# A change to a kernel

A Trainium2 kernel in raw Bass. Each change is traced through the code before it is run; then its result is given, and at the end why.

## The inputs

From the reference program:

~~~python
D_MODEL = 1024
BATCH = 1
SEQ = 256
DEPTH = 1
ATTN_HEADS = 8
ATTN_HEAD_DIM = D_MODEL // ATTN_HEADS
ATTN_WIDTH = ATTN_HEADS * ATTN_HEAD_DIM
MOBA_BLOCK = 256
MOBA_TOPK = 3
MOBA_Q_CHUNK = 32
REL_BUCKETS = 32
REL_MAX_DIST = 1024
SSM_INNER = 2 * D_MODEL
SSM_HEAD_DIM = 64
SSM_HEADS = SSM_INNER // SSM_HEAD_DIM
SSM_GROUPS = 4
SSM_HEADS_PER_GROUP = SSM_HEADS // SSM_GROUPS
SSM_STATE = 128
SSM_CONV = 4
SSM_CHUNK = 256
SSM_CONV_DIM = SSM_INNER + 2 * SSM_GROUPS * SSM_STATE
MEM_LEN = 256
MEM_HEADS = 4
MEM_HEAD_DIM = D_MODEL // MEM_HEADS
MEM_WIDTH = MEM_HEADS * MEM_HEAD_DIM
N_BRANCHES = 3
FFN_HIDDEN = ((8 * D_MODEL // 3 + 255) // 256) * 256
FFN_CONV = 3
NORM_EPS = 1e-6
IN_SIZES = (ATTN_WIDTH, ATTN_WIDTH, ATTN_WIDTH, SSM_INNER, SSM_CONV_DIM, SSM_HEADS, MEM_WIDTH, N_BRANCHES * D_MODEL)
IN_WIDTH = ATTN_WIDTH * 3 + SSM_INNER + SSM_CONV_DIM + SSM_HEADS + MEM_WIDTH + N_BRANCHES * D_MODEL
kernel_name = 'hybrid_moba_ssd_memory_gated_block'
def setup_inputs(seed: int = 0) -> dict:
    key = jax.random.key(seed)
    ks = jax.random.split(key, 24)
    f32 = jnp.float32
    def nrm(k, shape, scale):
        return jax.random.normal(k, shape, f32) * scale
    L = DEPTH
    D = D_MODEL
    F2 = 2 * FFN_HIDDEN
    dt0 = jnp.exp(jax.random.uniform(ks[8], (L, SSM_HEADS), f32, math.log(1e-3), math.log(1e-1)))
    return {
        'x': nrm(ks[0], (BATCH, SEQ, D), 1.0),
        'mem': nrm(ks[1], (BATCH, MEM_LEN, D), 1.0),
        'rel_bias': nrm(ks[2], (REL_BUCKETS, ATTN_HEADS), 0.3),
        'mix_norm_g': 1.0 + nrm(ks[3], (L, D), 0.05),
        'w_in': nrm(ks[4], (L, D, IN_WIDTH), D ** -0.5),
        'b_gate': nrm(ks[5], (L, N_BRANCHES * D), 0.1),
        'ssm_conv_w': nrm(ks[6], (L, SSM_CONV, SSM_CONV_DIM), SSM_CONV ** -0.5),
        'ssm_conv_b': nrm(ks[7], (L, SSM_CONV_DIM), 0.02),
        'ssm_dt_bias': dt0 + jnp.log(-jnp.expm1(-dt0)),
        'ssm_A_log': jnp.log(jax.random.uniform(ks[9], (L, SSM_HEADS), f32, 1.0, 16.0)),
        'ssm_D': 1.0 + nrm(ks[10], (L, SSM_HEADS), 0.1),
        'ssm_norm_g': 1.0 + nrm(ks[11], (L, SSM_INNER), 0.05),
        'mem_norm_g': 1.0 + nrm(ks[12], (L, D), 0.05),
        'w_mem_kv': nrm(ks[13], (L, D, 2 * MEM_WIDTH), D ** -0.5),
        'w_br_attn': nrm(ks[14], (L, ATTN_WIDTH, D), ATTN_WIDTH ** -0.5),
        'w_br_ssm': nrm(ks[15], (L, SSM_INNER, D), SSM_INNER ** -0.5),
        'w_br_mem': nrm(ks[16], (L, MEM_WIDTH, D), MEM_WIDTH ** -0.5),
        'w_out': nrm(ks[17], (L, D, D), D ** -0.5),
        'ffn_norm_g': 1.0 + nrm(ks[18], (L, D), 0.05),
        'w_ffn_up': nrm(ks[19], (L, D, F2), D ** -0.5),
        'ffn_conv_w': nrm(ks[20], (L, FFN_CONV, F2), FFN_CONV ** -0.5),
        'ffn_conv_b': nrm(ks[21], (L, F2), 0.02),
        'w_ffn_down': nrm(ks[22], (L, FFN_HIDDEN, D), FFN_HIDDEN ** -0.5),
        'final_norm_g': 1.0 + nrm(ks[23], (D,), 0.05),
    }
def setup_inputs(seed=0):
    import zlib
    import numpy as np
    out = dict(_drawn_inputs(seed))
    spreads = {}
    factors = {'b_gate': 2.681,
     'ssm_conv_b': 12.764,
     'mem_norm_g': 8.0,
     'ffn_conv_b': 11.756,
     'rel_bias': 7.014,
     'ssm_D': 4.634,
     'ssm_norm_g': 7.461,
     'ffn_norm_g': 4.865}
    for name, (base, spread) in spreads.items():
        noise = np.random.default_rng([zlib.crc32(name.encode()), seed]).standard_normal(out[name].shape)
        drawn = base * np.exp(spread * noise) if base else spread * noise
        out[name] = __import__('jax').numpy.asarray(drawn.astype(out[name].dtype))
    for name, factor in factors.items():
        out[name] = (out[name] * factor).astype(out[name].dtype)
    return out
~~~

## The kernel

This version passes the check below. Parts that the changes do not touch are left out, as marked.

~~~python
import numpy as np
import concourse.bass as bass
from concourse import mybir
F32 = mybir.dt.float32
F32R = mybir.dt.float32r
ALU = mybir.AluOpType
ACT = mybir.ActivationFunctionType
AX = mybir.AxisListType.X
P = 128
KB = 1024
EPS = 1e-6
MASKED = -1e30
D = 1024
T = 256
NT = T // P
KT = D // P
HEADS, DH = 8, 128
BUCKETS, MAX_DIST = 32, 1024
SSM = 2 * D
SHD = 64
SHEADS = SSM // SHD
GROUPS, STATE = 4, 128
HPG = SHEADS // GROUPS
GC = SSM // GROUPS
# ... lines 25 to 27 left out
MHEADS, MDH = 4, 256
# ... lines 29 to 32 left out
QC, KC, VC = 0, D, 2 * D
# ... lines 34 to 37 left out
DTC = CC + GROUPS * STATE
QMC = DTC + SHEADS
GATEC = QMC + D
# ... lines 41 to 46 stand in the diff
DT_STEPS = 19
def constants():
    p, c = np.arange(P)[:, None], np.arange(P)[None, :]
    upper = (c >= p).astype(np.float32)
    ones = np.ones((P, P), np.float32)
# ... lines 52 to 54 left out
    half = BUCKETS // 2
# ... lines 56 to 63 left out
def build(nc, x, mem, rel_bias, mix_norm_g, w_in, b_gate, ssm_conv_w, ssm_conv_b, ssm_dt_bias, ssm_A_log, ssm_D,
# ... lines 65 to 67 left out
    def place(name, at, shape, dtype=F32):
        return nc.alloc_sbuf_tensor_at(name, [P, *shape], dtype, offset=base + int(at * KB))
    w_raw = place("w_raw", 0, [SLOTS, CHUNK])
    w_hi = place("w_hi", 24, [SLOTS, CHUNK], F32R)
    w_lo = place("w_lo", 48, [SLOTS, CHUNK], F32R)
    tok_hi = place("tok_hi", 72, [KT, T], F32R)
    tok_lo = place("tok_lo", 80, [KT, T], F32R)
    sq = place("square_c", 88, [5 * P])
    ident, tri_wide, ones = sq[:, 0:P], sq[:, P:3 * P], sq[:, 4 * P:5 * P]
# ... lines 77 to 94 left out
    group_rstd = place("group_rstd", 99.71875, [NT * GROUPS])
    soft = place("soft", 97.375, [4, 4])
    msoft = place("msoft", 97.4375, [4, NT])
    R = 100
# ... lines 99 to 105 left out
    om_hi = place("om_hi", R + 8, [KT, T], F32R)
    om_lo = place("om_lo", R + 108, [KT, T], F32R)
    os_hi = place("os_hi", R + 24, [2 * KT, T], F32R)
    os_lo = place("os_lo", R + 40, [2 * KT, T], F32R)
    mg_hi = place("mg_hi", R + 24, [KT, T], F32R)
    mg_lo = place("mg_lo", R + 32, [KT, T], F32R)
    oa_hi = place("oa_hi", R + 56, [KT, T], F32R)
    oa_lo = place("oa_lo", R + 64, [KT, T], F32R)
    me_hi = place("me_hi", R + 72, [KT, T], F32R)
    me_lo = place("me_lo", R + 80, [KT, T], F32R)
# ... lines 116 to 138 left out
    sq_g = place("sq_g", R + 111, [GROUPS, T])
    cb = place("cb", R + 115, [3 * P])
    bias_t = place("bias_t", R + 24, [HEADS, 3 * P])
    mem_nat = place("mem_nat", R + 36, [NT, D])
    junk_m = place("junk_m", R + 48, [NT, D])
    prob = place("prob", R + 99, [2, 3 * P])
# ... lines 145 to 158 stand in the diff
    o_tmp = place("o_tmp", R + 116.5, [GT, T])
# ... lines 160 to 165 left out
    h_nat = place("h_nat", R + 100, [NT, D])
# ... lines 167 to 180 left out
    ps = nc.alloc_psum_tensor("ps", [P, 8, 512], F32)
# ... lines 182 to 184 left out
    sem = nc.alloc_semaphore
    loaded, hi_ready, lo_ready, gemm_done, bank_free = (
        [sem(f"{n}{s}") for s in range(SLOTS)] for n in ("loaded", "hi_ready", "lo_ready", "gemm_done", "bank_free"))
# ... lines 188 to 192 left out
    zeros_set, pow_set, skip_row = sem("zeros_set"), sem("pow_set"), sem("skip_row")
# ... lines 194 to 208 left out
    s_mm, s_biased, s_max, s_neg, p_exp, p_rec, p_norm, p_turned, pt_ready, o_mm, oa_hi_s, oa_lo_s = map(
        sem, ("s_mm", "s_biased", "s_max", "s_neg", "p_exp", "p_rec", "p_norm", "p_turned", "pt_ready", "o_mm",
              "oa_hi_s", "oa_lo_s"))
    norm_step, os_hi_s, os_lo_s = map(sem, ("norm_step", "os_hi_s", "os_lo_s"))
    m_in, m_sumsq, m_var, m_rstd, m_scaled, m_turned, m_hi, m_lo = map(
        sem, ("m_in", "m_sumsq", "m_var", "m_rstd", "m_scaled", "m_turned", "m_hi", "m_lo"))
    ms_mm, ms_max, ms_neg, mp_exp, mp_rec, mp_norm, mp_turned, mo_mm, om_hi_s, om_lo_s = map(
        sem, ("ms_mm", "ms_max", "ms_neg", "mp_exp", "mp_rec", "mp_norm", "mp_turned", "mo_mm", "om_hi_s", "om_lo_s"))
    qm_hi_s, km_hi_s, vm_hi_s, mpt_hi_s, mpt_ready = map(
# ... lines 218 to 223 stand in the diff
    pads_zero, conv_begun, f_step, g_tanh, g_silu, hid_done, hid_hi_s, hid_lo_s = map(
        sem, ("pads_zero", "conv_begun", "f_step", "g_tanh", "g_silu", "hid_done", "hid_hi_s", "hid_lo_s"))
    down_done, y_added, y_sumsq, y_var, y_rstd, y_scaled, y_out = map(
        sem, ("down_done", "y_added", "y_sumsq", "y_var", "y_rstd", "y_scaled", "y_out"))
    def load(sp, r, s, w, col):
        sp.wait_ge(lo_ready[s], r + 1)
        src = w[:, bass.ds(col, CW)].rearrange("(k p) n -> p k n", p=P)
        dst = w_raw[:, s, :].rearrange("p (k n) -> p k n", k=KT)
        for half in (slice(KT // 2, KT), slice(0, KT // 2)):
            sp.dma_start(dst[:, half, :], src[:, half, :]).then_inc(loaded[s], 16)
    def load_bc(sp, r, g):
        sp.wait_ge(lo_ready[0], r + 1)
        dst = w_raw[:, 0, :].rearrange("p (k n) -> p k n", k=KT)
# ... lines 237 to 242 stand in the diff
        dst = w_raw[:, s, :].rearrange("p (k n) -> p k n", k=2)
        for k in range(2):
            sp.dma_start(dst[:, k, :], src[:, k, :]).then_inc(loaded[s], 16)
    def split_hi(act, r, s, first=False):
# ... lines 247 to 250 left out
    def split_lo(dve, r, s):
        dve.wait_ge(hi_ready[s], r + 1)
        dve.tensor_tensor(w_lo[:, s, :], w_raw[:, s, :], w_hi[:, s, :].bitcast(F32),
                          ALU.subtract).then_inc(lo_ready[s], 1)
    def gemm_cols(pe, r, s, hi, lo, k0=0, banks=None, free=None, start=True, stop=True, tiles=None, between=None):
        pe.wait_ge(lo_ready[s], r + 2)
        for b in [s] if free is None else free:
            pe.wait_ge(bank_free[b], r + 1)
        for j in range(2):
            o = ps[:, s, j * T:(j + 1) * T] if banks is None else ps[:, banks[j], 0:T]
            mm = cols_part(pe, s, j, range(KT), o, hi, lo, k0, start, stop, None if j else tiles)
# ... lines 262 to 291 stand in the diff
                cut, w = slice(t * P, (t + 1) * P), slice(k * D + half * 512, k * D + half * 512 + 512)
                mm = three(pe, ps[:, 4 + 2 * t + half, :], (hi[:, k, cut], lo[:, k, cut]),
                           (w_hi[:, s, w], w_lo[:, s, w]), False, False, skip_group_check=True)
# ... lines 295 to 297 left out
    def open_bank(pe, b):
        z = zero_s[:].bitcast(mybir.dt.bfloat16)
        pe.matmul(ps[:, b, :].rearrange("p (a n) -> p a n", n=P), z, z.unsqueeze(1).to_broadcast([P, 4, P]),
                  start=True, stop=False, skip_group_check=True)
    def turn(pe, src, k, t, bank):
        o = (k % 2) * T + t * P
        return pe.transpose(ps[:, bank, o:o + P], src[:, t, k * P:(k + 1) * P], ident)
    def part_of(w, j):
        return w[:, 0, :].rearrange("p (k n) -> p k n", k=KT)[:, :, j * P:(j + 1) * P]
# ... lines 307 to 313 stand in the diff
        return v.rearrange("(a d) -> a d", a=1).to_broadcast([P, n])
# ... lines 315 to 323 left out
    with nc.Block() as block:
        @block.sync
        def _(sp):
# ... lines 327 to 394 left out
            for c0, at, n in ((0, LAG, P), (P, LAG - P, T)):
# ... lines 396 to 410 stand in the diff
                load(sp, RD + i, 2, wi, GATEC + CW * i)
            sp.wait_ge(os_lo_s, GROUPS)
            sp.wait_ge(om_lo_s, 4)
            sp.dma_start(h_nat[:], x_tiles).then_inc(x_again, 16)
            with sp.Fori(0, 4) as i:
# ... lines 416 to 426 stand in the diff
                r = f + (RG - 1)
                load(sp, r, 0, w_ffn_up[0], CW * f)
# ... lines 429 to 437 left out
        def _(pe):
# ... lines 439 to 512 left out
                rest_of_group(g)
# ... lines 514 to 543 stand in the diff
                    for t in range(NT):
                        mm = turn(pe, mem_nat, k, t, mem_bank(j))
                mm.then_inc(m_turned, 1)
            pe.wait_ge(v_ready, GROUPS)
# ... lines 548 to 561 stand in the diff
                pe.wait_ge(bank_free[1], RC + 2 + i)
                for t in range(NT):
                    for d in range(2):
                        cut = slice(t * P, (t + 1) * P)
# ... lines 566 to 568 left out
            def turn_mem_probs(n):
                pe.wait_ge(mp_norm, 2 * n)
                for m in range(2):
                    for t in range(NT):
                        mm = pe.transpose(ps[:, 4, m * T + t * P:m * T + (t + 1) * P], mprob[:, t, m * P:(m + 1) * P],
# ... lines 574 to 599 stand in the diff
                for t in range(NT):
                    n = t * GROUPS + g
                    o = (g % 2) * T + t * P
# ... lines 603 to 620 stand in the diff
            mem_attend(4)
            gemm_cols(pe, RD, 2, tok_hi, tok_lo)
# ... lines 623 to 627 left out
            pe.wait_ge(oa_lo_s, 4)
            pe.wait_ge(om_lo_s, 4)
            with pe.Fori(0, 4) as i:
                r = RE + i
# ... lines 632 to 676 stand in the diff
                        mm = pe.matmul(ps[:, 3, t * P:(t + 1) * P], stat[:, 4 + t:5 + t].to_broadcast([P, P]), ident,
# ... lines 678 to 694 left out
        def _(act):
# ... lines 696 to 767 left out
            def squares(n):
                act.wait_ge(v_ready, n)
                act.wait_ge(sq_step, 2 * n - 2)
                act.activation(sq_v[:], v_ssm[:, bass.ds(GT * n - GT, GT), :], ACT.Square).then_inc(squared, 1)
# ... lines 772 to 783 stand in the diff
                if first:
                    act.wait_ge(m_in, 16)
# ... lines 786 to 796 stand in the diff
                    for t in range(NT):
                        part = prob[:, a, 0:P] if t == 0 else prob[:, a, P:3 * P]
                        n = 2 * t + a
                        act.activation(part, part, ACT.Exp, bias=soft[:, 1, n:n + 1],
                                       accum_out=soft[:, 2, n:n + 1]).then_inc(p_exp, 1)
            heads(0, first=True)
            def mem_high(j):
                act.wait_ge(m_turned, j + 1)
                for k in (2 * j, 2 * j + 1):
                    act.activation(me_hi[:, k, :], ps[:, mem_bank(j), (k % 2) * T:(k % 2 + 1) * T], ACT.Copy,
                                   scale=cols_gate[:, 6 * KT + k:6 * KT + k + 1]).then_inc(m_hi, 1)
# ... lines 808 to 825 stand in the diff
                act.wait_ge(gemm_done[1], r + 1)
# ... lines 827 to 862 stand in the diff
            ssm_columns(0, first=True)
            with act.Fori(1, 4) as i:
                ssm_columns(i)
            with act.Fori(0, 4) as i:
# ... lines 867 to 872 left out
                act.activation(mg_hi[:, bass.ds(2 * i, 2), :], e_sum[:], ACT.Copy).then_inc(mg_hi_s, 1)
                split_hi(act, r + 1, 2)
            def h_high(c):
# ... lines 876 to 890 stand in the diff
            split_hi(act, RG, 0)
            def ffn(f, sa, ra, sb, rb, after_gate, after_up, last, first=False, final=False):
                for n, (s, r, pad, conv, tile) in enumerate(((sa, ra, pad_g, conv_g, 0), (sb, rb, pad_u, conv_u, FT))):
                    act.wait_ge(bank_free[s], r + 2)
# ... lines 895 to 923 left out
        def _(dve):
# ... lines 925 to 1081 left out
            def mem_low(j):
                dve.wait_ge(m_hi, 2 * j + 2)
                for k in (2 * j, 2 * j + 1):
# ... lines 1085 to 1098 stand in the diff
                    for t in range(NT):
                        dve.wait_ge(m_rstd, t + 1)
                        dve.tensor_scalar(mem_nat[:, t, :], mem_nat[:, t, :], stat[:, 2 + t:3 + t], None,
# ... lines 1102 to 1112 stand in the diff
                dve.wait_ge(s_biased, i + 1)
                dve.tensor_reduce(soft[:, 0, 0:2], prob[:, :, 0:P], AX, ALU.max).then_inc(s_max, 1)
                dve.tensor_reduce(soft[:, 0, 2:4], prob[:, :, P:3 * P], AX, ALU.max).then_inc(s_max, 1)
                dve.wait_ge(s_max, 2 * i + 2)
                dve.tensor_scalar(soft[:, 1, :], soft[:, 0, :], -1.0, None, ALU.mult).then_inc(s_neg, 1)
                dve.wait_ge(p_exp, 4 * i + 4)
                dve.reciprocal(soft[:, 3, :], soft[:, 2, :]).then_inc(p_rec, 1)
                dve.wait_ge(p_rec, i + 1)
                for a in range(2):
                    for t in range(NT):
                        part = prob[:, a, 0:P] if t == 0 else prob[:, a, P:3 * P]
                        dve.tensor_scalar(part, part, soft[:, 3, 2 * t + a:2 * t + a + 1], None,
# ... lines 1125 to 1164 stand in the diff
                                             rstd_g[:, bass.ds(i, 1), :].squeeze(1), ALU.mult,
                                             ALU.mult).then_inc(norm_step, 1)
                dve.wait_ge(os_hi_s, i + 1)
# ... lines 1168 to 1174 stand in the diff
                dve.tensor_scalar(msoft[:, 1, :], msoft[:, 0, :], -(MDH ** -0.5), None, ALU.mult).then_inc(ms_neg, 1)
# ... lines 1176 to 1178 left out
                for t in range(NT):
                    dve.tensor_scalar(mprob[:, t, :], mprob[:, t, :], msoft[:, 3, t:t + 1], None,
# ... lines 1181 to 1192 stand in the diff
                    tile = bass.ds(2 * i + j, 1)
                    dve.tensor_tensor(merged[:, tile, :], ps[:, j:j + 1, 0:T], g1[:, tile, :],
# ... lines 1195 to 1203 stand in the diff
            ssm_columns(0, first=True)
            with dve.Fori(1, 4) as i:
                ssm_columns(i)
            dve.wait_ge(g0_ready, 4)
            with dve.Fori(0, 4) as i:
# ... lines 1209 to 1220 left out
                dve.tensor_tensor(e_mem[:], halves(2), e_gate[:], ALU.mult).then_inc(bank_free[2], 1)
                dve.wait_ge(bank_free[2], r + 2)
                dve.tensor_tensor(e_sum[:], e_attn[:], e_mem[:], ALU.add).then_inc(e_summed, 1)
                dve.wait_ge(mg_hi_s, i + 1)
# ... lines 1225 to 1254 stand in the diff
            dve.wait_ge(rstd_b_ready, 1)
# ... lines 1256 to 1347 left out
~~~

## The check

Each version is built for the chip and then run in the instruction-level simulator with its race detector on. The run must end, and the outputs must be finite and agree with the reference within bounds. A version can fail by a data race, a semaphore race, a deadlock, NaN or inf, wrong values, a read of memory that it has not written, or a refusal by the build. The simulator fills memory that was never written with NaN and refuses most reads of bytes that still belong to an earlier tile.

## Change 1, to the kernel above

~~~diff
--- before.py
+++ after.py
@@ -41,6 +41,9 @@
 SLOTS = 3
 CW = 256
 CHUNK = KT * CW
+RW = 2 * CW
+HK = KT // 2
+V_BANKS, OUT_BANKS, H_BANKS = (2, 5), ((0, 3), (6, 7)), (4, 5, 0, 3)
 LAG = 2 * P - 1
 BIAS_W = 3 * P
 RA, RB, RC, RD, RE, RF, RG = 0, 8, 12, 16, 20, 24, 26
@@ -145,14 +148,14 @@
     prob_t = place("prob_t", R + 48, [2, 3 * P])
     k_t = place("k_t", R + 116.5, [2, T])
     q_t = place("q_t", R + 118.5, [2, T])
-    v_t = place("v_t", R + 120.5, [NT, 2 * DH])
+    v_t = place("v_t", R + 44, [NT, RW])
     qm_hi = place("qm_hi", R + 88, [2, T], F32R)
     qm_lo = place("qm_lo", R + 102, [2, T], F32R)
     km_hi = place("km_hi", R + 90, [2, T], F32R)
     km_lo = place("km_lo", R + 104, [2, T], F32R)
-    vm_hi = place("vm_hi", R + 92, [NT, MDH], F32R)
-    vm_lo = place("vm_lo", R + 120.5, [NT, MDH], F32R)
-    mprob = place("mprob", R + 94, [NT, T])
+    vm_hi = place("vm_hi", R + 92, [NT, RW], F32R)
+    vm_lo = place("vm_lo", R + 111, [NT, RW], F32R)
+    mprob = place("mprob", R + 108, [NT, T])
     mprob_hi = place("mprob_hi", R + 96, [NT, T], F32R)
     mprob_lo = place("mprob_lo", R + 106, [NT, T], F32R)
     rstd_g = place("rstd_g", R + 98, [GROUPS, T])
@@ -218,6 +221,7 @@
         sem, ("qm_hi_s", "km_hi_s", "vm_hi_s", "mpt_hi_s", "mpt_ready"))
     g0_ready, e_step, e_summed, mg_hi_s, mg_lo_s = map(
         sem, ("g0_ready", "e_step", "e_summed", "mg_hi_s", "mg_lo_s"))
+    out_done, h_added = sem("out_done"), sem("h_added")
     x_again, late_gain, h_sumsq, h_var, h_rstd, h_spread, rstd_b_ready, h_turned, h_hi, h_lo = map(
         sem, ("x_again", "late_gain", "h_sumsq", "h_var", "h_rstd", "h_spread", "rstd_b_ready", "h_turned", "h_hi",
               "h_lo"))
@@ -237,6 +241,13 @@
         for j, col in enumerate((BC, CC)):
             src = w_in[0][:, bass.ds(col + STATE * g, STATE)].rearrange("(k p) n -> p k n", p=P)
             sp.dma_start(dst[:, :, j * P:(j + 1) * P], src).then_inc(loaded[0], 16)
+    def load_wide(sp, r, s, w, n):
+        sp.wait_ge(lo_ready[s], r + 1)
+        half, kh = n
+        src = w[kh * HK * P:(kh + 1) * HK * P, half:half + RW].rearrange("(k p) n -> p k n", p=P)
+        dst = w_raw[:, s, :].rearrange("p (k n) -> p k n", k=HK)
+        for part in (slice(0, HK // 2), slice(HK // 2, HK)):
+            sp.dma_start(dst[:, part, :], src[:, part, :]).then_inc(loaded[s], 16)
     def load_down(sp, r, s, f):
         sp.wait_ge(lo_ready[s], r + 1)
         src = w_ffn_down[0][bass.ds(2 * P * f, 2 * P), :].rearrange("(k p) n -> p k n", p=P)
@@ -262,30 +273,31 @@
             if between is not None and j == 0:
                 between()
         mm.then_inc(gemm_done[s], 1)
-    def cols_part(pe, s, j, ks, o, hi, lo, k0=0, start=True, stop=True, tiles=None):
+    def cols_part(pe, s, j, ks, o, hi, lo, k0=0, start=True, stop=True, tiles=None, **kw):
         for k in ks:
             if tiles is not None:
                 pe.wait_ge(tiles[0], k // tiles[1] + 1)
             w = slice(k * CW + j * P, k * CW + (j + 1) * P)
             mm = three(pe, o, (w_hi[:, s, w], w_lo[:, s, w]), (hi[:, k0 + k, :], lo[:, k0 + k, :]),
-                       start and k == ks[0], stop and k == ks[-1])
+                       start and k == ks[0], stop and k == ks[-1], **kw)
         return mm
     def three(pe, o, a, b, start, stop, **kw):
         pe.matmul(o, a[0], b[0], start=start, stop=False, **kw)
         pe.matmul(o, a[0], b[1], start=False, stop=False, **kw)
         return pe.matmul(o, a[1], b[0], start=False, stop=stop, **kw)
-    def rows_part(pe, s, t, ks, hi, lo, start, stop, **kw):
-        for k in ks:
-            cut, w = slice(t * P, (t + 1) * P), slice(k * CW, (k + 1) * CW)
-            mm = three(pe, ps[:, s, t * CW:(t + 1) * CW], (hi[:, k, cut], lo[:, k, cut]),
-                       (w_hi[:, s, w], w_lo[:, s, w]), start and k == ks[0], stop and k == ks[-1], **kw)
+    def wide_part(pe, s, t, kh, bank, hi, lo):
+        for k in range(HK):
+            cut, w = slice(t * P, (t + 1) * P), slice(k * RW, (k + 1) * RW)
+            mm = three(pe, ps[:, bank, :], (hi[:, kh * HK + k, cut], lo[:, kh * HK + k, cut]),
+                       (w_hi[:, s, w], w_lo[:, s, w]), kh == 0 and k == 0, kh == 1 and k == HK - 1)
         return mm
-    def gemm_rows(pe, r, s, hi, lo):
-        pe.wait_ge(lo_ready[s], r + 2)
-        pe.wait_ge(bank_free[s], r + 1)
+    def gemm_wide(pe, r, kh, hi, lo):
+        pe.wait_ge(lo_ready[2], r + 2)
+        if kh == 0:
+            pe.wait_ge(bank_free[2], r + 1)
         for t in range(NT):
-            mm = rows_part(pe, s, t, range(KT), hi, lo, True, True)
-        mm.then_inc(gemm_done[s], 1)
+            mm = wide_part(pe, 2, t, kh, V_BANKS[t], hi, lo)
+        mm.then_inc(gemm_done[2], 1)
     def down_part(pe, s, t, hi, lo, done=None):
         for half in range(2):
             for k in range(2):
@@ -307,7 +319,7 @@
     def halfcols(n):
         return slice(n % 2 * (D // 2), (n % 2 + 1) * (D // 2))
     def mem_bank(j):
-        return (5, 6, 7, 7)[j]
+        return (6, 7, 6, 7)[j]
     def halves(b):
         return ps[:, b, :].rearrange("p (a n) -> p a n", a=2)
     def on_all(v, n):
@@ -396,15 +408,15 @@
                 src = bass.AP(tensor=bias_d.tensor, offset=at, ap=[[BIAS_W - 1, P], [P * BIAS_W, HEADS], [1, n]])
                 sp.dma_start(bias_t[:, :, c0:c0 + n], src).then_inc(bias_in, 16)
             sp.dma_start(mem_nat[:], mem[0].rearrange("(t p) d -> p t d", p=P)).then_inc(m_in, 16)
-            load(sp, RB, 2, wi, VC)
-            with sp.Fori(1, 4) as i:
+            load_wide(sp, RB, 2, wi, (VC, 0))
+            for i in range(1, 4):
                 load(sp, RB + i, 0, wi, KC + CW * i)
                 load(sp, RB + i, 1, wi, QC + CW * i)
-                load(sp, RB + i, 2, wi, VC + CW * i)
-            with sp.Fori(0, 4) as i:
+                load_wide(sp, RB + i, 2, wi, (VC + RW * (i // 2), i % 2))
+            for i in range(4):
                 load(sp, RC + i, 0, wi, QMC + CW * i)
                 load(sp, RC + i, 1, w_mem_kv[0], CW * i)
-                load(sp, RC + i, 2, w_mem_kv[0], D + CW * i)
+                load_wide(sp, RC + i, 2, w_mem_kv[0], (D + RW * (i // 2), i % 2))
             with sp.Fori(0, 4) as i:
                 load(sp, RD + i, 0, w_br_ssm[0, 0:D], CW * i)
                 load(sp, RD + i, 1, w_br_ssm[0, D:2 * D], CW * i)
@@ -416,11 +428,12 @@
                 load(sp, RE + i, 0, w_br_attn[0], CW * i)
                 load(sp, RE + i, 1, wi, GATEC + 2 * D + CW * i)
                 load(sp, RE + i, 2, w_br_mem[0], CW * i)
-            for c in range(3):
-                load(sp, RF, c, w_out[0], CW * c)
+            load_wide(sp, RF, 0, w_out[0], (0, 0))
+            load_wide(sp, RF, 1, w_out[0], (RW, 0))
+            load_wide(sp, RF, 2, w_out[0], (0, 1))
             sp.wait_ge(gemm_done[1], RE)
             sp.dma_start(gain_fin[:], on_all(final_norm_g, D)).then_inc(late_gain, 16)
-            load(sp, RF + 1, 0, w_out[0], CW * 3)
+            load_wide(sp, RF + 1, 0, w_out[0], (RW, 1))
             load(sp, RF + 1, 1, w_ffn_up[0], 0)
             load(sp, RF + 1, 2, w_ffn_up[0], FFN)
             with sp.Fori(1, F_STEPS) as f:
@@ -514,30 +527,31 @@
             def scores(i):
                 pe.wait_ge(bank_free[0], RB + 2 + i)
                 pe.wait_ge(bank_free[1], RB + 2 + i)
+                pe.wait_ge(pt_ready, 2 * i)
                 for a in range(2):
                     pe.matmul(ps[:, 3 + a, 0:P], q_t[:, a, 0:P], k_t[:, a, 0:P], start=True, stop=True)
                     mm = pe.matmul(ps[:, 3 + a, P:3 * P], q_t[:, a, P:T], k_t[:, a, :], start=True, stop=True)
                 mm.then_inc(s_mm, 1)
             def turn_probs(n):
-                pe.wait_ge(m_lo, 4)
                 for a in range(2):
                     pe.wait_ge(p_norm, 4 * n - 2 + 2 * a)
                     for b in range(3):
-                        mm = pe.transpose(ps[:, 5 + a, b * P:(b + 1) * P], prob[:, a, b * P:(b + 1) * P], ident)
+                        mm = pe.transpose(ps[:, 3 + a, b * P:(b + 1) * P], prob[:, a, b * P:(b + 1) * P], ident)
                     mm.then_inc(p_turned, 1)
             def attend(n):
-                pe.wait_ge(bank_free[2], RB + 1 + n)
+                pe.wait_ge(bank_free[2], RB + 3 + 2 * ((n - 1) // 2))
                 pe.wait_ge(pt_ready, 2 * n)
                 for a in range(2):
-                    pe.matmul(ps[:, 7, a * T:(a + 1) * T], v_t[:, 0, a * DH:(a + 1) * DH], prob_t[:, a, 0:T],
+                    at = (n - 1) % 2 * 2 * DH + a * DH
+                    pe.matmul(ps[:, 7, a * T:(a + 1) * T], v_t[:, 0, at:at + DH], prob_t[:, a, 0:T],
                               start=True, stop=False)
-                    mm = pe.matmul(ps[:, 7, a * T + P:(a + 1) * T], v_t[:, 1, a * DH:(a + 1) * DH],
+                    mm = pe.matmul(ps[:, 7, a * T + P:(a + 1) * T], v_t[:, 1, at:at + DH],
                                    prob_t[:, a, T:T + P], start=False, stop=True)
                 mm.then_inc(o_mm, 1)
             gemm_cols(pe, RB, 0, tok_hi, tok_lo)
             gemm_cols(pe, RB, 1, tok_hi, tok_lo)
             scan(GROUPS)
-            gemm_rows(pe, RB, 2, tok_hi, tok_lo)
+            gemm_wide(pe, RB, 0, tok_hi, tok_lo)
             scores(0)
             def turn_mem(j):
                 for k in (2 * j, 2 * j + 1):
@@ -548,14 +562,15 @@
             pe.wait_ge(m_scaled, NT)
             turn_mem(0)
             turn_mem(1)
-            turn_mem(2)
-            with pe.Fori(1, 4) as i:
+            for i in range(1, 4):
                 gemm_cols(pe, RB + i, 0, tok_hi, tok_lo)
+                if i > 1:
+                    pe.wait_ge(m_lo, 4)
+                    pe.wait_ge(oa_lo_s, i - 2)
+                    attend(i - 1)
                 turn_probs(i)
                 gemm_cols(pe, RB + i, 1, tok_hi, tok_lo)
-                pe.wait_ge(m_lo, 6)
-                attend(i)
-                gemm_rows(pe, RB + i, 2, tok_hi, tok_lo)
+                gemm_wide(pe, RB + i, i % 2, tok_hi, tok_lo)
                 scores(i)
             def mem_scores(i):
                 pe.wait_ge(bank_free[0], RC + 2 + i)
@@ -574,26 +589,33 @@
                                           ident)
                 mm.then_inc(mp_turned, 1)
             def mem_attend(n):
-                pe.wait_ge(bank_free[2], RC + 1 + n)
+                pe.wait_ge(bank_free[2], RC + 3 + 2 * ((n - 1) // 2))
                 pe.wait_ge(mpt_ready, n)
+                pe.wait_ge(om_lo_s, n - 1)
                 for d in range(2):
                     for m in range(2):
-                        cut = slice(d * P, (d + 1) * P)
-                        mm = three(pe, ps[:, 5, d * T:(d + 1) * T], (vm_hi[:, m, cut], vm_lo[:, m, cut]),
+                        at = (n - 1) % 2 * MDH + d * P
+                        cut = slice(at, at + P)
+                        mm = three(pe, ps[:, 6, d * T:(d + 1) * T], (vm_hi[:, m, cut], vm_lo[:, m, cut]),
                                    (mprob_hi[:, m, :], mprob_lo[:, m, :]), m == 0, m == 1)
                 mm.then_inc(mo_mm, 1)
-            pe.wait_ge(oa_lo_s, 3)
+            pe.wait_ge(m_lo, 4)
+            pe.wait_ge(oa_lo_s, 2)
+            turn_mem(2)
             turn_mem(3)
             gemm_cols(pe, RC, 0, tok_hi, tok_lo)
+            pe.wait_ge(m_lo, KT)
+            attend(3)
             turn_probs(4)
             pe.wait_ge(sq_step, 2 * GROUPS)
             for t in range(NT):
                 for g in range(GROUPS):
                     n = t * GROUPS + g
-                    mm = pe.matmul(ps[:, 3, n:n + 1], sq_g[:, g, t * P:(t + 1) * P], ones[:, 0:1], start=True,
+                    mm = pe.matmul(ps[:, 6, n:n + 1], sq_g[:, g, t * P:(t + 1) * P], ones[:, 0:1], start=True,
                                    stop=True)
             mm.then_inc(group_mm, 1)
             gemm_cols(pe, RC, 1, me_hi, me_lo, tiles=(m_lo, 1))
+            pe.wait_ge(oa_lo_s, 3)
             attend(4)
             pe.wait_ge(group_pow, 1)
             for g in range(GROUPS):
@@ -603,18 +625,20 @@
                     mm = pe.matmul(ps[:, 3 + g // 2, o:o + P], group_rstd[:, n:n + 1].to_broadcast([P, P]), ident,
                                    start=True, stop=True)
             mm.then_inc(group_spread, 1)
-            gemm_rows(pe, RC, 2, me_hi, me_lo)
+            gemm_wide(pe, RC, 0, me_hi, me_lo)
             pe.wait_ge(rstd_g_ready, 1)
             mem_scores(0)
-            with pe.Fori(1, 4) as i:
+            for i in range(1, 4):
                 gemm_cols(pe, RC + i, 0, tok_hi, tok_lo)
+                if i > 1:
+                    mem_attend(i - 1)
                 turn_mem_probs(i)
                 gemm_cols(pe, RC + i, 1, me_hi, me_lo)
-                mem_attend(i)
-                gemm_rows(pe, RC + i, 2, me_hi, me_lo)
+                gemm_wide(pe, RC + i, i % 2, me_hi, me_lo)
                 mem_scores(i)
             pe.wait_ge(os_lo_s, 2)
             gemm_cols(pe, RD, 0, os_hi, os_lo, 0, (0, 1), (0, 1), stop=False)
+            mem_attend(3)
             turn_mem_probs(4)
             pe.wait_ge(os_lo_s, GROUPS)
             gemm_cols(pe, RD, 1, os_hi, os_lo, KT, (0, 1), (), start=False)
@@ -632,45 +656,50 @@
                 gemm_cols(pe, r, 0, oa_hi, oa_lo)
                 gemm_cols(pe, r, 1, tok_hi, tok_lo)
                 gemm_cols(pe, r, 2, om_hi, om_lo)
-            pe.wait_ge(zeros_set, 1)
-            pe.wait_ge(mg_lo_s, 3)
-            for c in range(2):
-                pe.wait_ge(lo_ready[c], RF + 2)
-                pe.wait_ge(bank_free[c], RF + 1)
-                open_bank(pe, c)
-                for t in range(NT):
-                    rows_part(pe, c, t, range(0, 6), mg_hi, mg_lo, False, False, skip_group_check=True)
+            def out_part(s, t, half, kh):
+                return wide_part(pe, s, t, kh, OUT_BANKS[half][t], mg_hi, mg_lo)
+            pe.wait_ge(mg_lo_s, 2)
+            for half in range(2):
+                pe.wait_ge(lo_ready[half], RF + 2)
+                pe.wait_ge(bank_free[0], RF + 1)
+                out_part(half, 0, half, 0)
+                out_part(half, 1, half, 0).then_inc(gemm_done[half], 1)
             pe.wait_ge(mg_lo_s, 4)
-            for c in range(2):
-                for t in range(NT):
-                    mm = rows_part(pe, c, t, range(6, KT), mg_hi, mg_lo, False, False, skip_group_check=True)
-                mm.then_inc(gemm_done[c], 1)
-            gemm_rows(pe, RF, 2, mg_hi, mg_lo)
+            pe.wait_ge(lo_ready[2], RF + 2)
+            out_part(2, 0, 0, 1).then_inc(out_done, 1)
+            out_part(2, 1, 0, 1).then_inc(gemm_done[2], 1)
             def turn_h(c):
                 for k in (2 * c, 2 * c + 1):
                     for t in range(NT):
-                        mm = turn(pe, h_nat, k, t, 4 + c)
+                        mm = turn(pe, h_nat, k, t, H_BANKS[c])
                 mm.then_inc(h_turned, 1)
-            pe.wait_ge(bank_free[0], RF + 2)
+            pe.wait_ge(lo_ready[0], RF + 3)
+            out_part(0, 0, 1, 1).then_inc(out_done, 1)
+            pe.wait_ge(bank_free[0], RF + 3)
+            pe.wait_ge(bank_free[1], RF + 2)
             turn_h(0)
-            pe.wait_ge(bank_free[1], RF + 2)
             turn_h(1)
-            pe.wait_ge(lo_ready[0], RF + 3)
-            rows_part(pe, 0, 0, range(KT), mg_hi, mg_lo, True, True)
-            pe.wait_ge(bank_free[2], RF + 2)
-            turn_h(2)
-            rows_part(pe, 0, 1, range(KT), mg_hi, mg_lo, True, True).then_inc(gemm_done[0], 1)
-            pe.wait_ge(h_lo, 6)
+            out_part(0, 1, 1, 1).then_inc(gemm_done[0], 1)
+            pe.wait_ge(zeros_set, 1)
+            pe.wait_ge(h_lo, HK)
             for s in (1, 2):
                 pe.wait_ge(lo_ready[s], RF + 3)
-                cols_part(pe, s, 0, range(0, 6), ps[:, s, 0:T], tok_hi, tok_lo, stop=False)
+                pe.wait_ge(bank_free[s], RF + 1)
+                open_bank(pe, s)
+                for j in range(2):
+                    cols_part(pe, s, j, range(0, HK), ps[:, s, j * T:(j + 1) * T], tok_hi, tok_lo, start=False,
+                              stop=False, skip_group_check=True)
                 if s == 1:
-                    pe.wait_ge(bank_free[0], RF + 3)
+                    pe.wait_ge(bank_free[2], RF + 2)
+                    pe.wait_ge(h_added, 1)
+                    turn_h(2)
                     turn_h(3)
             pe.wait_ge(h_lo, KT)
             for s in (1, 2):
-                cols_part(pe, s, 0, range(6, KT), ps[:, s, 0:T], tok_hi, tok_lo, start=False)
-                cols_part(pe, s, 1, range(KT), ps[:, s, T:2 * T], tok_hi, tok_lo).then_inc(gemm_done[s], 1)
+                for j in range(2):
+                    mm = cols_part(pe, s, j, range(HK, KT), ps[:, s, j * T:(j + 1) * T], tok_hi, tok_lo, start=False,
+                                   stop=False, skip_group_check=True)
+                mm.then_inc(gemm_done[s], 1)
                 if s == 1:
                     pe.wait_ge(h_rstd, NT)
                     for t in range(NT):
@@ -772,12 +801,17 @@
             group(0, first=True)
             with act.Fori(1, GROUPS) as g:
                 group(g)
+            def attended_hi(n):
+                act.wait_ge(o_mm, n)
+                act.activation(oa_hi[:, 2 * n - 2:2 * n, :], halves(7), ACT.Copy).then_inc(oa_hi_s, 1)
             def heads(i, first=False):
                 r = RB + i
                 split_hi(act, r + 1, 0)
+                if i > 1:
+                    attended_hi(i - 1)
                 if not first:
                     act.wait_ge(p_turned, 2 * i - 1)
-                    act.activation(prob_t[:, 0, :], ps[:, 5, 0:3 * P], ACT.Copy).then_inc(pt_ready, 1)
+                    act.activation(prob_t[:, 0, :], ps[:, 3, 0:3 * P], ACT.Copy).then_inc(pt_ready, 1)
                 act.wait_ge(gemm_done[1], r + 1)
                 act.activation(q_t[:], halves(1), ACT.Copy, scale=DH ** -0.5).then_inc(bank_free[1], 1)
                 split_hi(act, r + 1, 1)
@@ -786,11 +820,10 @@
                     for t in range(NT):
                         act.activation(junk_m[:, t, :], mem_nat[:, t, :], ACT.Square,
                                        accum_out=stat[:, 2 + t:3 + t]).then_inc(m_sumsq, 1)
-                if not first:
-                    act.wait_ge(o_mm, i)
-                    act.activation(oa_hi[:, bass.ds(2 * (i - 1), 2), :], halves(7), ACT.Copy).then_inc(oa_hi_s, 1)
-                act.wait_ge(gemm_done[2], r + 1)
-                act.activation(v_t[:], halves(2), ACT.Copy).then_inc(bank_free[2], 1)
+                if i % 2:
+                    act.wait_ge(gemm_done[2], r + 1)
+                    act.activation(v_t[:], ps[:, V_BANKS[0]:V_BANKS[1] + 1:V_BANKS[1] - V_BANKS[0], :],
+                                   ACT.Copy).then_inc(bank_free[2], 2)
                 split_hi(act, r + 1, 2)
                 act.wait_ge(s_neg, i + 1)
                 for a in range(2):
@@ -808,18 +841,24 @@
             squares(GROUPS)
             mem_high(0)
             mem_high(1)
+            for i in range(1, 4):
+                heads(i)
             mem_high(2)
-            with act.Fori(1, 4) as i:
-                heads(i)
             mem_high(3)
+            def mem_attended_hi(n):
+                act.wait_ge(mo_mm, n)
+                act.activation(om_hi[:, 2 * n - 2:2 * n, :], halves(6), ACT.Copy).then_inc(om_hi_s, 1)
             def mem_head(i, first=False):
                 r = RC + i
                 act.wait_ge(gemm_done[0], r + 1)
                 act.activation(qm_hi[:], halves(0), ACT.Copy).then_inc(qm_hi_s, 1)
                 if first:
+                    attended_hi(3)
                     act.wait_ge(p_turned, 7)
-                    act.activation(prob_t[:, 0, :], ps[:, 5, 0:3 * P], ACT.Copy).then_inc(pt_ready, 1)
+                    act.activation(prob_t[:, 0, :], ps[:, 3, 0:3 * P], ACT.Copy).then_inc(pt_ready, 1)
                 else:
+                    if i > 1:
+                        mem_attended_hi(i - 1)
                     act.wait_ge(mp_turned, i)
                     act.activation(mprob_hi[:], halves(4), ACT.Copy).then_inc(mpt_hi_s, 1)
                 split_hi(act, r + 1, 0)
@@ -827,36 +866,34 @@
                 act.activation(km_hi[:], halves(1), ACT.Copy).then_inc(km_hi_s, 1)
                 split_hi(act, r + 1, 1)
                 if first:
-                    act.wait_ge(o_mm, 4)
-                    act.activation(oa_hi[:, KT - 2:KT, :], halves(7), ACT.Copy).then_inc(oa_hi_s, 1)
+                    attended_hi(4)
                     act.wait_ge(group_spread, 1)
                     act.activation(rstd_g[:].rearrange("p a n -> p (a n)"), ps[:, 3:5, :].rearrange("p a n -> p (a n)"),
                                    ACT.Copy).then_inc(rstd_g_ready, 1)
-                else:
-                    act.wait_ge(mo_mm, i)
-                    act.activation(om_hi[:, bass.ds(2 * (i - 1), 2), :], halves(5), ACT.Copy).then_inc(om_hi_s, 1)
                 act.wait_ge(norm_step, GT * i + GT)
                 act.activation(os_hi[:, bass.ds(GT * i, GT), :], o_tmp[:], ACT.Copy).then_inc(os_hi_s, 1)
-                act.wait_ge(gemm_done[2], r + 1)
-                act.activation(vm_hi[:], halves(2), ACT.Copy).then_inc(vm_hi_s, 1)
+                if i % 2:
+                    act.wait_ge(gemm_done[2], r + 1)
+                    act.activation(vm_hi[:], ps[:, V_BANKS[0]:V_BANKS[1] + 1:V_BANKS[1] - V_BANKS[0], :],
+                                   ACT.Copy).then_inc(vm_hi_s, 1)
                 act.wait_ge(ms_neg, i + 1)
                 for t in range(NT):
                     act.activation(mprob[:, t, :], ps[:, 3, t * T:(t + 1) * T], ACT.Exp, bias=msoft[:, 1, t:t + 1],
                                    scale=MDH ** -0.5, accum_out=msoft[:, 2, t:t + 1]).then_inc(mp_exp, 1)
                 split_hi(act, r + 1, 2)
             mem_head(0, first=True)
-            with act.Fori(1, 4) as i:
+            for i in range(1, 4):
                 mem_head(i)
             def ssm_columns(i, first=False):
                 r = RD + i
                 split_hi(act, r + 1, 0)
                 if first:
+                    mem_attended_hi(3)
                     act.wait_ge(mp_turned, 4)
                     act.activation(mprob_hi[:], halves(4), ACT.Copy).then_inc(mpt_hi_s, 1)
                 split_hi(act, r + 1, 1)
                 if first:
-                    act.wait_ge(mo_mm, 4)
-                    act.activation(om_hi[:, KT - 2:KT, :], halves(5), ACT.Copy).then_inc(om_hi_s, 1)
+                    mem_attended_hi(4)
                 act.wait_ge(gemm_done[2], r + 1)
                 gate_tanh(act, tanh_d, 2, 2 * i)
                 split_hi(act, r + 1, 2)
@@ -876,15 +913,13 @@
                 act.wait_ge(h_turned, c + 1)
                 for j in range(2):
                     k = 2 * c + j
-                    act.activation(tok_hi[:, k, :], ps[:, 4 + c, j * T:(j + 1) * T], ACT.Copy,
+                    act.activation(tok_hi[:, k, :], ps[:, H_BANKS[c], j * T:(j + 1) * T], ACT.Copy,
                                    scale=cols_gate[:, 5 * KT + k:5 * KT + k + 1]).then_inc(h_hi, 1)
             split_hi(act, RF + 1, 0)
             split_hi(act, RF + 1, 1)
-            h_high(0)
-            h_high(1)
             split_hi(act, RF + 1, 2)
-            h_high(2)
-            h_high(3)
+            for c in range(4):
+                h_high(c)
             for t in range(NT):
                 act.activation(h_sc[:, t, :], h_nat[:, t, :], ACT.Square,
                                accum_out=stat[:, 4 + t:5 + t]).then_inc(h_sumsq, 1)
@@ -1085,14 +1120,21 @@
                     dve.scalar_tensor_tensor(me_lo[:, k, :], ps[:, mem_bank(j), (k % 2) * T:(k % 2 + 1) * T],
                                              cols_gate[:, 6 * KT + k:6 * KT + k + 1], me_hi[:, k, :].bitcast(F32),
                                              ALU.mult, ALU.subtract).then_inc(m_lo, 1)
+            def attended_lo(n):
+                dve.wait_ge(oa_hi_s, n)
+                two = slice(2 * n - 2, 2 * n)
+                dve.tensor_tensor(oa_lo[:, two, :], halves(7), oa_hi[:, two, :].bitcast(F32),
+                                  ALU.subtract).then_inc(oa_lo_s, 1)
             def heads(i, first=False):
                 r = RB + i
                 dve.wait_ge(gemm_done[0], r + 1)
                 dve.tensor_copy(k_t[:], halves(0)).then_inc(bank_free[0], 1)
                 split_lo(dve, r + 1, 0)
+                if i > 1:
+                    attended_lo(i - 1)
                 if not first:
                     dve.wait_ge(p_turned, 2 * i)
-                    dve.tensor_copy(prob_t[:, 1, :], ps[:, 6, 0:3 * P]).then_inc(pt_ready, 1)
+                    dve.tensor_copy(prob_t[:, 1, :], ps[:, 4, 0:3 * P]).then_inc(pt_ready, 1)
                 split_lo(dve, r + 1, 1)
                 if first:
                     scan_out(GROUPS)
@@ -1102,11 +1144,6 @@
                                           ALU.mult).then_inc(m_scaled, 1)
                     dve.wait_ge(bias_in, 32)
                     dve.wait_ge(v_ready, GROUPS)
-                else:
-                    dve.wait_ge(oa_hi_s, i)
-                    last = bass.ds(2 * (i - 1), 2)
-                    dve.tensor_tensor(oa_lo[:, last, :], halves(7), oa_hi[:, last, :].bitcast(F32),
-                                      ALU.subtract).then_inc(oa_lo_s, 1)
                 dve.wait_ge(s_mm, i + 1)
                 dve.tensor_tensor(prob[:], ps[:, 3:5, 0:3 * P], bias_t[:, bass.ds(2 * i, 2), :],
                                   ALU.add).then_inc(s_biased, 1)
@@ -1125,40 +1162,42 @@
                                           ALU.mult).then_inc(p_norm, 1)
                 if first:
                     sum_squares(GROUPS)
-                    for j in range(3):
-                        mem_low(j)
+                    mem_low(0)
+                    mem_low(1)
                 split_lo(dve, r + 1, 2)
             heads(0, first=True)
-            with dve.Fori(1, 4) as i:
+            for i in range(1, 4):
                 heads(i)
+            mem_low(2)
             mem_low(3)
             def low(bank, hi, lo, ready, n, done):
                 dve.wait_ge(ready, n)
                 dve.tensor_tensor(lo[:], halves(bank), hi[:].bitcast(F32), ALU.subtract).then_inc(done, 1)
+            def mem_attended_lo(n):
+                dve.wait_ge(om_hi_s, n)
+                two = slice(2 * n - 2, 2 * n)
+                dve.tensor_tensor(om_lo[:, two, :], halves(6), om_hi[:, two, :].bitcast(F32),
+                                  ALU.subtract).then_inc(om_lo_s, 1)
             def mem_head(i, first=False):
                 r = RC + i
                 low(0, qm_hi, qm_lo, qm_hi_s, i + 1, bank_free[0])
+                if i > 1:
+                    mem_attended_lo(i - 1)
                 if not first:
                     low(4, mprob_hi, mprob_lo, mpt_hi_s, i, mpt_ready)
                 split_lo(dve, r + 1, 0)
                 if first:
+                    attended_lo(3)
                     dve.wait_ge(p_turned, 8)
-                    dve.tensor_copy(prob_t[:, 1, :], ps[:, 6, 0:3 * P]).then_inc(pt_ready, 1)
+                    dve.tensor_copy(prob_t[:, 1, :], ps[:, 4, 0:3 * P]).then_inc(pt_ready, 1)
                     dve.wait_ge(group_mm, 1)
-                    dve.tensor_scalar(group_rstd[:], ps[:, 3, 0:NT * GROUPS], 1.0 / GC, EPS, ALU.mult,
+                    dve.tensor_scalar(group_rstd[:], ps[:, 6, 0:NT * GROUPS], 1.0 / GC, EPS, ALU.mult,
                                       ALU.add).then_inc(group_var, 1)
                 low(1, km_hi, km_lo, km_hi_s, i + 1, bank_free[1])
                 split_lo(dve, r + 1, 1)
                 if first:
-                    dve.wait_ge(oa_hi_s, 4)
-                    dve.tensor_tensor(oa_lo[:, KT - 2:KT, :], halves(7), oa_hi[:, KT - 2:KT, :].bitcast(F32),
-                                      ALU.subtract).then_inc(oa_lo_s, 1)
+                    attended_lo(4)
                     dve.wait_ge(rstd_g_ready, 1)
-                else:
-                    dve.wait_ge(om_hi_s, i)
-                    last = bass.ds(2 * (i - 1), 2)
-                    dve.tensor_tensor(om_lo[:, last, :], halves(5), om_hi[:, last, :].bitcast(F32),
-                                      ALU.subtract).then_inc(om_lo_s, 1)
                 for c in range(GT):
                     dve.scalar_tensor_tensor(o_tmp[:, c, :], v_ssm[:, bass.ds(GT * i + c, 1), :].squeeze(1),
                                              cols_gate[:, bass.ds(3 * KT + GT * i + c, 1)],
@@ -1168,7 +1207,10 @@
                 four = bass.ds(GT * i, GT)
                 dve.tensor_tensor(os_lo[:, four, :], o_tmp[:], os_hi[:, four, :].bitcast(F32),
                                   ALU.subtract).then_inc(os_lo_s, 1)
-                low(2, vm_hi, vm_lo, vm_hi_s, i + 1, bank_free[2])
+                if i % 2:
+                    dve.wait_ge(vm_hi_s, i // 2 + 1)
+                    dve.tensor_tensor(vm_lo[:], ps[:, V_BANKS[0]:V_BANKS[1] + 1:V_BANKS[1] - V_BANKS[0], :],
+                                      vm_hi[:].bitcast(F32), ALU.subtract).then_inc(bank_free[2], 2)
                 dve.wait_ge(ms_mm, i + 1)
                 dve.tensor_reduce(msoft[:, 0, :], halves(3), AX, ALU.max).then_inc(ms_max, 1)
                 dve.wait_ge(ms_max, i + 1)
@@ -1181,12 +1223,13 @@
                                       ALU.mult).then_inc(mp_norm, 1)
                 split_lo(dve, r + 1, 2)
             mem_head(0, first=True)
-            with dve.Fori(1, 4) as i:
+            for i in range(1, 4):
                 mem_head(i)
             def ssm_columns(i, first=False):
                 r = RD + i
                 split_lo(dve, r + 1, 0)
                 if first:
+                    mem_attended_lo(3)
                     low(4, mprob_hi, mprob_lo, mpt_hi_s, 4, mpt_ready)
                 dve.wait_ge(gemm_done[1], r + 1)
                 for j in range(2):
@@ -1195,9 +1238,7 @@
                                       ALU.mult).then_inc(bank_free[j], 1)
                 split_lo(dve, r + 1, 1)
                 if first:
-                    dve.wait_ge(om_hi_s, 4)
-                    dve.tensor_tensor(om_lo[:, KT - 2:KT, :], halves(5), om_hi[:, KT - 2:KT, :].bitcast(F32),
-                                      ALU.subtract).then_inc(om_lo_s, 1)
+                    mem_attended_lo(4)
                 dve.wait_ge(bank_free[2], r + 2)
                 gate(g0[:, bass.ds(2 * i, 2), :], tanh_d[:], g0_ready)
                 split_lo(dve, r + 1, 2)
@@ -1225,30 +1266,32 @@
                 dve.tensor_tensor(mg_lo[:, two, :], e_sum[:], mg_hi[:, two, :].bitcast(F32),
                                   ALU.subtract).then_inc(mg_lo_s, 1)
                 split_lo(dve, r + 1, 2)
-            def add_h(r, s, c):
-                dve.wait_ge(gemm_done[s], r + 1)
-                part = h_nat[:, :, c * CW:(c + 1) * CW]
-                dve.tensor_tensor(part, halves(s), part, ALU.add).then_inc(bank_free[s], 1)
+            def add_h(n):
+                done, by = ((bank_free[0], 2), (bank_free[1], 1), (bank_free[2], 1), (h_added, 1))[n]
+                product = ((out_done, 1), (gemm_done[2], RF + 1), (out_done, 2), (gemm_done[0], RF + 2))[n]
+                dve.wait_ge(*product)
+                part = h_nat[:, n % 2, n // 2 * RW:(n // 2 + 1) * RW]
+                dve.tensor_tensor(part, ps[:, OUT_BANKS[n // 2][n % 2], :], part, ALU.add).then_inc(done, by)
             def h_low(c):
                 dve.wait_ge(h_hi, 2 * c + 2)
                 for j in range(2):
                     k = 2 * c + j
-                    dve.scalar_tensor_tensor(tok_lo[:, k, :], ps[:, 4 + c, j * T:(j + 1) * T],
+                    dve.scalar_tensor_tensor(tok_lo[:, k, :], ps[:, H_BANKS[c], j * T:(j + 1) * T],
                                              cols_gate[:, 5 * KT + k:5 * KT + k + 1], tok_hi[:, k, :].bitcast(F32),
                                              ALU.mult, ALU.subtract).then_inc(h_lo, 1)
             dve.memset(pad_g[:, :, 0:FTAPS - 1], 0.0).then_inc(pads_zero, 1)
             dve.memset(pad_u[:, :, 0:FTAPS - 1], 0.0).then_inc(pads_zero, 1)
             dve.wait_ge(x_again, 16)
-            add_h(RF, 0, 0)
-            add_h(RF, 1, 1)
             split_lo(dve, RF + 1, 0)
             split_lo(dve, RF + 1, 1)
-            add_h(RF, 2, 2)
+            add_h(0)
+            add_h(1)
+            split_lo(dve, RF + 1, 2)
+            add_h(2)
             h_low(0)
             h_low(1)
+            add_h(3)
             h_low(2)
-            split_lo(dve, RF + 1, 2)
-            add_h(RF + 1, 0, 3)
             h_low(3)
             dve.wait_ge(h_spread, 1)
             dve.tensor_copy(rstd_b[:], ps[:, 3, 0:T]).then_inc(rstd_b_ready, 1)
~~~

### Trace

1. The hunks in order:
- Constants: adds `RW`=512, `HK`=4 and the bank tables `V_BANKS`, `OUT_BANKS`, `H_BANKS`.
- Placement: `v_t` moves to R+44 and grows. `vm_hi` grows at R+92, `vm_lo` moves to R+111 and grows, and `mprob` moves to R+108.
- Semaphores: adds `out_done` and `h_added`.
- Loads: adds `load_wide`.
- PE helpers: `cols_part` takes `**kw`; `wide_part` and `gemm_wide` replace the row gemms (banks 2 and 5).
- `mem_bank` becomes 6,7,6,7.
- Sync: wide loads for V, memory V and `w_out`.
- PE attention: probabilities turn in banks 3 and 4, and `attend` runs one trip late.
- PE memory attention: output goes to bank 6 one trip late, and `group_mm` uses bank 6.
- PE output: banks 0,3,6,7, with turns in 4,5,0,3.
- ACT and DVE: matching moves, with static loops, `attended_*`, `mem_attended_*` and a new `add_h`.

2. Is a wide load shaped correctly? The source slice is 4·128 rows by 512 columns, viewed as [128,4,512]. `dst` splits CHUNK=2048 into 4×512. The two DMAs add 32 to `loaded[s]`, as `load` does. The shapes agree.

3. Does V's `bank_free[2]` count stay level? `gemm_wide(RB,0)` waits RB+1 = 9. ACT adds 2 at i=1, giving 11. The gemm at i=2 (kh=0) waits RB+2+1 = 11, and i=3 adds 2 for 13 = RC+1. `attend(1)` and `attend(2)` wait 11; `attend(3)` and `attend(4)` wait 13. Every value is reached before the PE needs it.

4. Can `v_t` be overwritten while `attend(2)` reads it? The next `v_t` write is in ACT `heads(3)`, after `attended_hi(2)`, which holds `act.wait_ge(o_mm, n)` with n=2. That wait closes it.

5. Do banks 3 and 4 clash between scores and turned probabilities? `turn_probs(i)` waits for `p_norm`, which follows DVE's read of the scores. `scores(i)` now has `pe.wait_ge(pt_ready, 2 * i)`, covering both copies out. Banks 6 and 7 are reused for `turn_mem(2)` and `turn_mem(3)` after `m_lo` 4 and `oa_lo_s` 2. `attend(3)` follows `m_lo` KT. Each reuse has its wait.

6. Bytes of the moved buffers, as KiB from R:
- `v_t` [2,512] fp32 covers 44–48, after `mem_nat` 36–44 and before `prob_t` at 48.
- `vm_hi` covers 92–96, up to `mprob_hi` 96–98.
- `mprob` [2,256] covers 108–110, and `vm_lo` [2,512] covers 111–115.
- `sq_g` covers 111–115, and `om_lo` [8,256] at R+108 covers 108–116.
- `os_lo` covers 40–56.

Among the placements printed here, three overlaps need lifetimes: `v_t` with `os_lo`, `vm_lo` with `sq_g`, and `mprob` and `vm_lo` with `om_lo`.

7. `v_t` and `os_lo`: group 1 of `os_lo` is 44–48, written by DVE in `mem_head(1)`. DVE has passed `attended_lo(4)` in `mem_head(0)`, which waits `oa_hi_s` 4, and ACT gave that after `o_mm` 4. The last `v_t` read is complete, so this overlap is ordered.

8. `vm_lo` and `sq_g`: the first `vm_lo` write is in DVE `mem_head(1)`. DVE waited `group_mm` 1 in `mem_head(0)`, and that increment sits on the last matmul reading `sq_g`. The Trainium skill's TensorE page states that matmuls complete in program order, so the earlier ones are done too. Closed.

9. `mprob` and `om_lo`: `mem_attended_lo(n)` writes `om_lo[:, 2n-2:2n, :]`, tiles of 1 KiB. For n=1 that is R+108 to R+110, exactly `mprob`. In the code before, `mprob` stood at 94–96 and `vm_lo` at 120.5, both clear of `om_lo`. The placement hunk leaves the `om_lo` line alone, so both buffers now hold the same bytes.

10. Are they live together? In trip 1, ACT `mem_head(1)` writes `mprob` with Exp, then DVE normalises it, bringing `mp_norm` to 4. PE trip 2 runs:
- `gemm_cols(RC+2, 0)`;
- `mem_attend(1)`, ending `mo_mm` = 1;
- `turn_mem_probs(2)`, which waits `mp_norm` 4 and transposes from `mprob`, ending `mp_turned` = 2.

11. ACT trip 2 runs `mem_attended_hi(1)`, waiting `mo_mm` 1 and giving `om_hi_s` 1. It waits for `mp_turned` 2 only afterwards. DVE trip 2 runs `low(0, ...)`, waiting `qm_hi_s` 3, which stems from the PE's gemm before `mem_attend(1)`. Then `mem_attended_lo(1)` does `dve.wait_ge(om_hi_s, n)` with n=1 and writes 108–110.

12. Does anything hold that DVE write behind the PE transposes of `mprob`? The waits reach only to `mo_mm` = 1, one step earlier in PE order. `dve.wait_ge(ready, n)` on `mpt_hi_s` 2, which does follow `mp_turned` 2, stands in `low(4, ...)` after the write. The transposes and the `om_lo` write therefore have no ordering edge. This is a read against a write on the same SBUF bytes by two engines.

13. The consequences run further. Exp of trip 2 rewrites 108–110 over the finished `om_lo` tiles 0 and 1, which the final branch gemm reads. `mem_attended_lo(2)` writes 110–112, and the later `vm_lo` of trip 3 (111–115) overwrites tile 3. The low parts of the memory output would be large wrong numbers even under a lucky schedule. These come after the unordered pair in step 12.

14. Could something fail earlier? Memory V's `bank_free[2]` needs 13, 15, 15, 17, 17 for `mem_attend(1)`'s predecessor gemm and the attends. DVE adds 2 in trips 1 and 3, giving 15 and 17. `mem_attend(1)` waits RC+3 = 15, reached in trip 1. `mem_attend(2)` needs `om_lo_s` 1, given by DVE trip 2 before any later PE signal. No cycle appears before trip 2. Group variance in bank 6 is read by DVE before `mpt_ready` 1, which orders `mem_attend(1)` there.

15. The output phase briefly: `add_h(0)` adds 2 to `bank_free[0]`, reaching RF+3, and `add_h(1)` and `add_h(2)` add one each. The PE waits RF+3 and RF+2 match. Turns into bank 0 follow `add_h(0)`, and turns into bank 3 follow `h_added`. The chunk-0 memory lines between R+108 and R+110 before `mem_head(0)` are partly left out, and nothing rests on them.

16. Forecast: the counts and banks appear sound, but `mprob` shares R+108 to R+110 with `om_lo`. On the second looped memory head, DVE's `om_lo` write is unordered with PE's transposes of `mprob`. The missing edge exists on every schedule and precedes the wrong values, so the race detector should report it first.

Verdict before the run: it fails with a data race (chance of passing: 3 in 100).

### Result

The version failed with a data race.

~~~text
RaceCondition: Single-core race (core 0)
WRITE(om_lo_87) without proper synchronization with prior op READ(mprob_135) which is PE instruction #2207, but this WRITE is only synchronized with PE instructions through #2206.
Prior Instruction I-2301 :  PE Matmult wait:S[mp_norm]>=4 out=[dt.float32@ps_set+2048:[[4096, 128], [1, 128]]] in=[dt.float32@square_c_54_set:[[640, 128], [1, 128]], dt.float32@mprob_135_set:[[512, 128], [1, 128]]] start_tensor_calc=True stop_tensor_calc=True is_transpose=True tile_size=(128, 128) tile_position=(0, 0) 
Current Instruction I-5072 : DVE TensorTensor wait:S[om_hi_s]>=1 out=[dt.float32r@om_lo_87_set:[[2048, 128], [1, 512]]] in=[dt.float32@ps_set+3072:[[4096, 128], [1, 512]], dt.float32@om_hi_86_set:[[2048, 128], [1, 512]]] op=AluOpType.subtract  update:S[om_lo_s]++1
~~~

## Trying a fix

Steps 9 to 12 found it: PE #2207, the `mprob_135` transpose behind `mp_norm` 4, is unordered with DVE's `om_lo_87` write behind `om_hi_s` 1. Step 13's `vm_lo` overlap also needs separate bytes; `o_tmp` can yield its slot, dying before `om_lo` tiles 4 to 7 are written.

~~~diff
--- before.py
+++ after.py
@@ -155,10 +155,10 @@
     km_lo = place("km_lo", R + 104, [2, T], F32R)
     vm_hi = place("vm_hi", R + 92, [NT, RW], F32R)
-    vm_lo = place("vm_lo", R + 111, [NT, RW], F32R)
-    mprob = place("mprob", R + 108, [NT, T])
+    vm_lo = place("vm_lo", R + 116.5, [NT, RW], F32R)
+    mprob = place("mprob", R + 120.5, [NT, T])
     mprob_hi = place("mprob_hi", R + 96, [NT, T], F32R)
     mprob_lo = place("mprob_lo", R + 106, [NT, T], F32R)
     rstd_g = place("rstd_g", R + 98, [GROUPS, T])
-    o_tmp = place("o_tmp", R + 116.5, [GT, T])
+    o_tmp = place("o_tmp", R + 112, [GT, T])
     tanh_d = place("tanh_d", R + 88, [2, T])
     e_attn = place("e_attn", R + 90, [2, T])
~~~

`vm_lo` takes 116.5 to 120.5 and `mprob` 120.5 to 122.5, both clear of `om_lo` and within the old extent. `o_tmp` at 112 to 116 meets only `om_lo` tiles 4 to 7, written after `os_hi_s` 4; `sq_g` is dead by `rstd_g_ready`. The risk is a left-out buffer on 116.5 to 120.5 written before `mem_attend(4)` finishes, or a later fault in the output phase. Neither is visible, so passing is likely. Chance of passing: 80 in 100.

The patched version passed the check.

The run confirms that separate bytes end the reported race, with no later fault in the simulator; the patched version was not run on a chip. It cures the fault: the patch touches only placements, adds no wait and gives up no part of the change. "meets only `om_lo` tiles 4 to 7" is false: `cb`, 115 to 116.5, also shares 115 to 116. Moving `vm_lo` and `o_tmp` was not tested apart.

## Why change 1 failed

The deciding rule, that accesses by two engines to the same bytes need an ordering edge when at least one of them is a write, comes from the message; the Trainium skill's architecture page also calls unsynced concurrent access to the same memory a real hazard.

Before the change no edge was needed here: `mprob` at `R + 94` and `vm_lo` at `R + 120.5` were both clear of `om_lo`.

A chip would be harmed (not run): trip 2's Exp overwrites finished tiles that `gemm_cols(pe, r, 2, om_hi, om_lo)` reads.

The trace in hindsight. Steps 9 to 12 decided it, and the message confirms their pair.

Step 13's further fault, `vm_lo` at 111 to 115 over `om_lo` tile 3, was never reported by a run; the patched version removes it by placement. The trace missed that `mem_attended_lo(3)` writes 112 to 114, inside the failing version's `vm_lo`, before `mem_attend(4)` reads it. The same move removes that.

Step 15 sets left-out lines aside. The pass supports the counts and bank reuse of steps 3 to 5, 14 and 15 in the simulator.

To carry over. When a change moves or widens buffers placed at fixed offsets, or shifts when they are written or read, compare every new byte range with the other placements. Where two buffers meet, check that each write to the shared bytes is ordered after the last reader of the data it replaces.
